# One transformer layer with band attention, spatial gating and convolutional feed-forward

A Trainium2 kernel in Tile, and a series of changes to it. Each change is traced through the code, then its result is given.

The kernel normalises and modulates nine 128-token tiles in three chunks of 384 and keeps them transposed in `h1T` as high and low `F32R` parts, so that `mm3` forms each product from three matmuls. It then computes the spatial-gating branch, the attention branch with prompt and sample units run as generators by `pipeline`, the gated merge, and the feed-forward part over 22 blocks. Many of the SBUF tiles share 14 slots of tag `s`. PSUM is divided into tags `mm` and `tp` with three banks each and tag `s` with two. Every load, copy and matmul is ordered by the dependencies that Tile derives from the order in which the code writes and reads each tile.

## The inputs

The reference program's inputs, by name, type and shape:

~~~text
x_prompt: float32 [1, 1024, 1024]
x_sample: float32 [8, 16, 1024]
cache_attn_k: float32 [1, 8, 128, 8, 64]
cache_attn_v: float32 [1, 8, 128, 8, 64]
cache_ffn_conv: float32 [1, 8, 2, 2816]
c_prompt: float32 [1, 1024]
c_sample: float32 [8, 1024]
norm1_g: float32 [1, 1024]
norm2_g: float32 [1, 1024]
w_ada: float32 [1, 1024, 6144]
b_ada: float32 [1, 6144]
w_in: float32 [1, 1024, 4608]
q_norm_g: float32 [1, 64]
k_norm_g: float32 [1, 64]
rel_bias: float32 [1, 8, 257]
v_norm_g: float32 [1, 512]
w_spatial: float32 [1, 4, 128, 128]
b_spatial: float32 [1, 4, 128]
w_out_a: float32 [1, 512, 1024]
w_out_b: float32 [1, 512, 1024]
w_out: float32 [1, 1024, 1024]
w_ffn_in: float32 [1, 1024, 5632]
ffn_conv_w: float32 [1, 3, 2816]
ffn_conv_b: float32 [1, 2816]
w_ffn_out: float32 [1, 2816, 1024]
~~~

## The kernel

This version passes the check below.

~~~python
from contextlib import ExitStack
import concourse.bass as bass
import concourse.tile as tile
from concourse import mybir
from concourse._compat import with_exitstack
from concourse.masks import make_identity
F32 = mybir.dt.float32
F32R = mybir.dt.float32r
AF = mybir.ActivationFunctionType
ALU = mybir.AluOpType
AX = mybir.AxisListType
P = 128
D = 1024
KD = D // P
SEQ = 1024
NTP = SEQ // P
NT = NTP + 1
TOK = NT * P
CH = 384
NC = TOK // CH
DB, DS = 8, 16
H, DH = 8, 64
DA = H * DH
NPAIR = H // 2
NREL = 257
BAND = 640
DFF = 2816
NF = DFF // P
EPS = 1e-6
NEG = -1.0e30
@with_exitstack
def tile_layer(ctx: ExitStack, tc: tile.TileContext, io):
    nc = tc.nc
    pe, act, dve, pool, sp = nc.tensor, nc.scalar, nc.vector, nc.gpsimd, nc.sync
    ctx_h = ExitStack()
    const = ctx.enter_context(tc.tile_pool(name="const", bufs=1))
    xp = ctx.enter_context(tc.tile_pool(name="xp", bufs=1))
    wp = ctx.enter_context(tc.tile_pool(name="wp", bufs=9))
    wst = ctx.enter_context(tc.tile_pool(name="wst", bufs=5))
    slot = ctx.enter_context(tc.tile_pool(name="slot", bufs=14))
    psum = ctx.enter_context(tc.tile_pool(name="psum", bufs=3, space=bass.MemoryType.PSUM))
    dram = ctx.enter_context(tc.tile_pool(name="dram", bufs=1, space=bass.MemoryType.DRAM))
    def dap(t, off, ap):
        return bass.AP(tensor=t.tensor, offset=t.offset + off, ap=ap)
    def stile(n, name, dt=F32):
        t = slot.tile([P, 1152], dt, tag="s", name=name)
        return t[:, :n]
    def mmps(name, n=512):
        return psum.tile([P, 512], F32, tag="mm", name=name, bufs=3)[:, :n]
    def tpps(name, n=512):
        return psum.tile([P, 512], F32, tag="tp", name=name, bufs=3)[:, :n]
    def split(hi, lo, src, eng=None):
        act.activation(hi, src, AF.Copy)
        (eng or dve).tensor_tensor(lo, src, hi.bitcast(F32), ALU.subtract)
    def load_w(src, shape, name, eng=None):
        n = 1
        for s in shape:
            n *= s
        st = wst.tile([P, 512], F32, tag="wst", name=f"{name}s")
        dst = st[:, :n]
        if len(shape) == 2:
            dst = dst.rearrange("p (a b) -> p a b", a=shape[0])
        if len(shape) == 3:
            dst = dst.rearrange("p (c a b) -> p c a b", c=shape[0], a=shape[1])
            for i in range(shape[0]):
                sp.dma_start(dst[:, i], src[:, i])
        else:
            sp.dma_start(dst, src)
        w = wp.tile([P, 2, 512], F32R, tag="w", name=name)
        split(w[:, 0, :n], w[:, 1, :n], st[:, :n], eng)
        return w
    def mm3(ps, pairs):
        n = len(pairs)
        for i, (ah, al, bh, bl) in enumerate(pairs):
            pe.matmul(ps, lhsT=ah, rhs=bh, start=(i == 0), stop=False)
            pe.matmul(ps, lhsT=ah, rhs=bl, start=False, stop=False)
            pe.matmul(ps, lhsT=al, rhs=bh, start=False, stop=(i == n - 1))
    def mm_tok(ps, xT, w, t, n):
        c, o = divmod(t * P, CH)
        hi, lo = xT[0][c], xT[1][c]
        mm3(ps, [(hi[:, k, o:o + P], lo[:, k, o:o + P], w[k][:, 0, :n], w[k][:, 1, :n]) for k in range(len(w))])
    def mm_feat(ps, xT, w, o, c):
        hi, lo = xT[0][c], xT[1][c]
        mm3(ps, [(w[k][:, 0, o:o + P], w[k][:, 1, o:o + P], hi[:, k, :], lo[:, k, :]) for k in range(len(w))])
    def new_xT(name):
        return [[xp.tile([P, KD, CH], F32R, tag=f"x{a}{c}", name=f"{name}{a}{c}") for c in range(NC)] for a in range(2)]
    ident = const.tile([P, P], F32, name="ident")
    make_identity(nc, ident)
    mhalf = const.tile([P, 4], F32, name="mhalf")
    pool.memset(mhalf, -0.5)
    def rstd_of(ss, n, width, pl, name):
        r = pl.tile([P, n], F32, tag=f"rs{n}", name=name, bufs=3)
        pool.tensor_scalar(r, ss, 1.0 / width, EPS, ALU.mult, ALU.add)
        pool.tensor_tensor(r, r, mhalf[:, 0:n], ALU.pow)
        return r
    NPAR = 3 * NF + NF + KD + KD + 1
    parT = const.tile([P, P], F32, name="parT")
    G1 = const.tile([P, KD, 9], F32, name="G1")
    G2 = const.tile([P, KD, 9], F32, name="G2")
    S1 = const.tile([P, KD, 9], F32, name="S1")
    S2 = const.tile([P, KD, 9], F32, name="S2")
    ada_d = dram.tile([3, P, 512], F32, name="ada_d")
    mb_d = dram.tile([KD, P, TOK], F32, name="mb_d")
    ga_d = dram.tile([KD, P, TOK], F32, name="ga_d")
    x1_d = dram.tile([TOK, D], F32, name="x1_d")
    rel_d = dram.tile([H, 512], F32, name="rel_d")
    relx_d = dram.tile([H, P, 512], F32, name="relx_d")
    x_p = io["x_prompt"].rearrange("b s d -> (b s) d")
    x_s = io["x_sample"].rearrange("b s d -> (b s) d")
    def xrows(t):
        return x_p[t * P:(t + 1) * P, :] if t < NTP else x_s
    w_in = io["w_in"][0]
    w_ada = io["w_ada"][0]
    cond = ctx_h.enter_context(tc.tile_pool(name="cond", bufs=1))
    cT = cond.tile([P, KD, 32], F32, name="cT")
    bp = ctx_h.enter_context(tc.tile_pool(name="bp", bufs=1))
    craw = stile(D, "craw")
    dve.memset(craw, 0.0)
    xts = {}
    def load_x(c):
        for t in range(3 * c, 3 * c + 3):
            xts[t] = stile(D, f"x{t}")
            sp.dma_start(xts[t], xrows(t))
    load_x(0)
    sp.dma_start(craw[0:1, :], io["c_prompt"])
    sp.dma_start(craw[1:9, :], io["c_sample"])
    ada_u, ada_buf = {}, []
    def load_ada(q):
        for u in range(4):
            n = 4 * q + u
            if n % 3 == 0:
                ada_buf.append(xp.tile([P, 3, D], F32, tag=f"x{n // 3 % 2}2", name=f"adaw0_{n}"))
            dst = ada_buf[-1][:, n % 3, :].rearrange("p (k n) -> p k n", k=4)
            c0 = (u // 2) * D + q * 256
            r0 = (u % 2) * 512
            sp.dma_start(dst, w_ada[r0:r0 + 512, c0:c0 + 256].rearrange("(k r) n -> r k n", k=4))
            ada_u[q, u] = dst
    load_ada(0)
    parr = cond.tile([P, P], F32, name="parr")
    pool.memset(parr, 0.0)
    r = 0
    rowsrc = [(io["ffn_conv_w"][0].rearrange("j (f p) -> (j f) p", p=P), 3 * NF),
              (io["ffn_conv_b"].rearrange("o (f p) -> (o f) p", p=P), NF),
              (io["norm1_g"].rearrange("o (f p) -> (o f) p", p=P), KD),
              (io["norm2_g"].rearrange("o (f p) -> (o f) p", p=P), KD)]
    for src, n in rowsrc:
        sp.dma_start(parr[r:r + n, :], src)
        r += n
    sp.dma_start(parr[r:r + 1, 0:DH], io["q_norm_g"])
    sp.dma_start(parr[r:r + 1, DH:P], io["q_norm_g"])
    bt0 = stile(512, "adab0").rearrange("p (q n) -> p q n", q=4)
    for j in range(4):
        sp.dma_start(bt0[32 * j:32 * j + 32], dap(io["b_ada"], (j // 2) * D + (j % 2) * P, [[0, 32], [256, 4], [1, P]]))
    def load_block(src, n0, n, name, nk=KD, eng=None):
        return [load_w(src[k * P:(k + 1) * P, n0:n0 + n], [n], f"{name}_{k}", eng) for k in range(nk)]
    def load_pairs(src, n0, name, nk=KD):
        w = []
        for k in range(0, nk, 2):
            t = load_w(src[k * P:(k + 2) * P, n0:n0 + 256].rearrange("(k r) n -> r k n", k=2), [2, 256], f"{name}_{k}")
            w += [t[:, :, 0:256], t[:, :, 256:512]]
        return w
    csil = stile(D, "csil")
    act.activation(csil, craw, AF.Silu)
    for g in range(2):
        ps = tpps(f"cps{g}")
        for j in range(4):
            k = 4 * g + j
            pe.transpose(ps[:, j * P:(j + 1) * P], csil[:, k * P:(k + 1) * P], ident)
        dve.tensor_copy(cT[:, 4 * g:4 * g + 4, :], ps.rearrange("p (j r) -> p j r", j=4)[:, :, 0:32])
    junk = stile(D, "junk")
    def normalise(xt, pl, jk, nm):
        ss = pl.tile([P, 1], F32, tag="ss", name=f"{nm}ss", bufs=4)
        act.activation(jk, xt, AF.Square, accum_out=ss)
        r = rstd_of(ss, 1, D, pl, f"{nm}r")
        dve.tensor_scalar(xt, xt, r, None, ALU.mult)
    def transpose_k(c, k, xs, nm):
        ps = tpps(f"{nm}ps{c}_{k}", CH)
        for i in range(3):
            pe.transpose(ps[:, i * P:(i + 1) * P], xs[i][:, k * P:(k + 1) * P], ident)
        return ps
    def modulate(xT, c, k, x, G, S, pl, nm):
        npr = CH if c < NC - 1 else CH - P
        t = pl.tile([P, CH], F32, tag="modt", name=f"{nm}t{c}_{k}", bufs=3)
        hi, lo = xT[0][c][:, k, :], xT[1][c][:, k, :]
        on_act = k % 3 == 2
        if on_act:
            act.activation(t[:, :npr], x[:, :npr], AF.Identity, bias=S[:, k, 0:1], scale=G[:, k, 0:1])
        else:
            dve.tensor_scalar(t[:, :npr], x[:, :npr], G[:, k, 0:1], S[:, k, 0:1], ALU.mult, ALU.add)
        if npr < CH:
            tv = t[:, npr:].rearrange("p (b s) -> p b s", b=DB)
            pv = x[:, npr:].rearrange("p (b s) -> p b s", b=DB)
            dve.tensor_tensor(tv, pv, G[:, k, 1:9].unsqueeze(2).to_broadcast([P, DB, DS]), ALU.mult)
            dve.tensor_tensor(tv, tv, S[:, k, 1:9].unsqueeze(2).to_broadcast([P, DB, DS]), ALU.add)
        act.activation(hi, t, AF.Copy)
        (dve if on_act else pool).tensor_tensor(lo, t, hi.bitcast(F32), ALU.subtract)
    def early_chunk(c):
        xnT = [stile(3 * CH, f"xnT{c}_{i}") for i in range(3)]
        for t in range(3 * c, 3 * c + 3):
            normalise(xts[t], bp, junk, f"x{t}")
        xk = []
        for k in range(KD):
            ps = transpose_k(c, k, [xts[t] for t in range(3 * c, 3 * c + 3)], "h1")
            dst = xnT[k // 3][:, (k % 3) * CH:(k % 3 + 1) * CH]
            if k % 2:
                act.activation(dst, ps, AF.Copy)
            else:
                dve.tensor_copy(dst, ps)
            xk.append(dst)
        return xk
    xk = [early_chunk(0)]
    ps = tpps("parps")
    pe.transpose(ps[:, 0:P], parr, ident)
    dve.tensor_copy(parT, ps[:, 0:P])
    convw = parT[:, 0:3 * NF].rearrange("p (j f) -> p j f", j=3)
    convb = parT[:, 3 * NF:4 * NF]
    n1g = parT[:, 4 * NF:4 * NF + KD]
    n2g = parT[:, 4 * NF + KD:4 * NF + 2 * KD]
    qgc = const.tile([P, 1], F32, name="qgc")
    dve.tensor_scalar(qgc, parT[:, NPAR - 1:NPAR], DH ** -0.5, None, ALU.mult)
    def ada_T(sb, g):
        pst = tpps(f"adat{g}")
        for b in range(4):
            pe.transpose(pst[:, b * P:(b + 1) * P], sb[:, b * P:(b + 1) * P], ident)
        return pst.rearrange("p (b j r) -> p j b r", b=4, j=4)
    def bc9(v):
        return v.unsqueeze(2).to_broadcast([P, KD, 9])
    h1T = new_xT("h1T")
    wv = []
    NE = 5
    vbps = [mmps(f"vbps{t}") for t in range(3)]
    vb34 = psum.tile([P, 2, 512], F32, tag="s", name="vbps34", bufs=1)
    vbps += [vb34[:, 0, :], vb34[:, 1, :]]
    def mm_tok_k(ps, xT, w, t, k, n):
        c, o = divmod(t * P, CH)
        ah, al = xT[0][c][:, k, o:o + P], xT[1][c][:, k, o:o + P]
        pe.matmul(ps, lhsT=ah, rhs=w[:, 0, :n], start=(k == 0), stop=False)
        pe.matmul(ps, lhsT=ah, rhs=w[:, 1, :n], start=False, stop=False)
        pe.matmul(ps, lhsT=al, rhs=w[:, 0, :n], start=False, stop=(k == KD - 1))
    for q in range(4):
        for k in (2 * q, 2 * q + 1):
            wv.append(load_w(w_in[k * P:(k + 1) * P, 2048:2560], [512], f"wv_{k}", pool))
        if q == 0:
            load_x(1)
        if q < 3:
            load_ada(q + 1)
        ps = tpps(f"adaps0_{q}", P)
        for k in range(KD):
            for j in range(4):
                pe.matmul(ps[32 * j:32 * j + 32, :], lhsT=cT[:, k, :], rhs=ada_u[q, 2 * (j // 2) + k // 4][:, k % 4, (j % 2) * P:(j % 2 + 1) * P], start=(k == 0), stop=(k == KD - 1))
        sb = bp.tile([P, P], F32, tag="adasb", name=f"adasb0_{q}", bufs=2)
        dve.tensor_tensor(sb, ps, bt0[:, q, :], ALU.add)
        pst = tpps(f"adat0_{q}", P)
        pe.transpose(pst, sb, ident)
        pv = pst.rearrange("p (j r) -> p j r", j=4)
        qs = slice(2 * q, 2 * q + 2)
        act.activation(S1[:, qs, :], pv[:, 0:2, 0:9], AF.Copy)
        dve.tensor_scalar(G1[:, qs, :], pv[:, 2:4, 0:9], 1.0, None, ALU.add)
        dve.tensor_tensor(G1[:, qs, :], G1[:, qs, :], n1g[:, qs].unsqueeze(2).to_broadcast([P, 2, 9]), ALU.mult)
        if q == 0:
            xk.append(early_chunk(1))
        for c in range(2):
            for k in (2 * q, 2 * q + 1):
                modulate(h1T, c, k, xk[c][k], G1, S1, bp, "h1")
            for k in (2 * q, 2 * q + 1):
                for t in range(3 * c, min(3 * c + 3, NE)):
                    mm_tok_k(vbps[t], h1T, wv[k], t, k, 512)
    def ada_rest():
        for g in (1, 2):
            ps = tpps(f"adaps{g}")
            for k in range(KD):
                st = [stile(D, f"adaw{g}_{k}_{hf}") for hf in range(2)]
                for hf in range(2):
                    n0 = g * 2048 + hf * D
                    sp.dma_start(st[hf], w_ada[k * P:(k + 1) * P, n0:n0 + D])
                for j in range(4):
                    pe.matmul(ps[32 * j:32 * j + 32, :], lhsT=cT[:, k, :], rhs=st[j // 2][:, (j % 2) * 512:(j % 2 + 1) * 512], start=(k == 0), stop=(k == KD - 1))
                yield
            bt = stile(512, f"adab{g}")
            for j in range(4):
                sp.dma_start(bt[32 * j:32 * j + 32, :], dap(io["b_ada"], g * 2048 + j * 512, [[0, 32], [1, 512]]))
            sb = stile(512, f"adasb{g}")
            dve.tensor_tensor(sb, ps, bt, ALU.add)
            sp.dma_start(ada_d[g], sb)
            av = ada_T(sb, g)
            for j in range(2):
                if g == 1:
                    dve.tensor_copy(S2[:, 4 * j:4 * j + 4, :], av[:, 2 + j, :, 0:9])
                else:
                    dve.tensor_scalar(G2[:, 4 * j:4 * j + 4, :], av[:, j, :, 0:9], 1.0, None, ALU.add)
            if g == 2:
                dve.tensor_tensor(G2, G2, bc9(n2g), ALU.mult)
            yield
    ada_steps = ada_rest()
    if True:
        vg = bp.tile([P, 512], F32, name="vg")
        sp.dma_start(vg, dap(io["v_norm_g"], 0, [[0, P], [1, 512]]))
        bsp = bp.tile([P, 4, P], F32, name="bsp")
        sp.dma_start(bsp, dap(io["b_spatial"], 0, [[0, P], [P, 4], [1, P]]))
        wsr = stile(512, "wsr").rearrange("p (g s) -> p g s", g=4)
        sp.dma_start(wsr, io["w_spatial"][0].rearrange("g t s -> t g s"))
        wsT = bp.tile([P, 4, P], F32, name="wsT")
        ps = tpps("wsps")
        for g in range(4):
            pe.transpose(ps[:, g * P:(g + 1) * P], wsr[:, g, :], ident)
        dve.tensor_copy(wsT, ps.rearrange("p (g t) -> p g t", g=4))
        pool.affine_select(wsT, wsT, pattern=[[0, 4], [1, P]], compare_op=ALU.is_ge, fill=0.0, base=0, channel_multiplier=-1)
        wss = bp.tile([P, 4, P], F32, name="wss")
        pool.memset(wss, 0.0)
        for b in range(DB):
            sp.dma_start(wss[DS * b:DS * (b + 1), :, DS * b:DS * (b + 1)], wsT[0:DS, :, 0:DS])
        mix = [stile(TOK, f"mix{g}") for g in range(4)]
        def mix_tile(t, vn):
            ws = wsT if t < NTP else wss
            mp = tpps(f"mixps{t}")
            for g in range(4):
                pe.matmul(mp[:, g * P:(g + 1) * P], lhsT=vn[:, g * P:(g + 1) * P], rhs=ws[:, g, :], start=True, stop=True)
            for g in range(4):
                md, ms, bs = mix[g][:, t * P:(t + 1) * P], mp[:, g * P:(g + 1) * P], bsp[:, g, :]
                if t == NTP:
                    md, ms = md.rearrange("p (b s) -> p b s", b=DB), ms.rearrange("p (b s) -> p b s", b=DB)
                    bs = bsp[:, g, 0:DS].unsqueeze(1).to_broadcast([P, DB, DS])
                dve.tensor_tensor(md, ms, bs, ALU.add)
        pmix = None
        load_x(2)
        for i in range(6, 9):
            normalise(xts[i], bp, junk, f"x{i}")
        for k in range(KD):
            ps = transpose_k(2, k, [xts[i] for i in range(6, 9)], "h1")
            modulate(h1T, 2, k, ps, G1, S1, bp, "h1")
        for t in range(NT):
            if t < NE:
                ps = vbps[t]
            else:
                ps = mmps(f"vbps{t}")
                mm_tok(ps, h1T, wv, t, 512)
            gv = bp.tile([P, 512], F32, tag="gv", name=f"gv{t}", bufs=2)
            act.activation(gv, ps, AF.Gelu_apprx_tanh)
            vn = bp.tile([P, 512], F32, tag="vn", name=f"vn{t}", bufs=2)
            ss = bp.tile([P, 1], F32, tag="ss", name=f"vss{t}", bufs=4)
            act.activation(vn, gv, AF.Square, accum_out=ss)
            r = rstd_of(ss, 1, 512, bp, f"vr{t}")
            dve.scalar_tensor_tensor(vn, gv, r, vg, ALU.mult, ALU.mult)
            if t == NTP:
                sp.dma_start(io["o_spv"].rearrange("o b s g d -> (o b s) (g d)"), vn)
            if pmix:
                mix_tile(*pmix)
            pmix = (t, vn)
        mix_tile(*pmix)
        obT = [[], []]
        for g in range(4):
            if g % 2 == 0:
                wu = load_pairs(w_in, 1536 + 128 * g, f"wu{g}")
            oh, ol = stile(TOK, f"obh{g}", F32R), stile(TOK, f"obl{g}", F32R)
            for c in range(NC):
                cs = slice(c * CH, (c + 1) * CH)
                ps = mmps(f"ubps{g}_{c}", CH)
                mm_feat(ps, h1T, wu, (g % 2) * P, c)
                u = bp.tile([P, 512], F32, tag="gv", name=f"u{g}_{c}", bufs=2)[:, :CH]
                act.activation(u, ps, AF.Gelu_apprx_tanh)
                dve.tensor_tensor(u, u, mix[g][:, cs], ALU.mult)
                split(oh[:, cs], ol[:, cs], u)
            obT[0].append(oh)
            obT[1].append(ol)
        relt = stile(D, "relt")
        relr, rele = relt[0:H, 512:512 + NREL], relt[0:H, 0:512]
        sp.dma_start(relr, io["rel_bias"][0])
        pool.memset(rele[:, 510:512], 0.0)
        dve.tensor_copy(rele[:, 0:255], relr[:, 256:257].to_broadcast([H, 255]))
        dve.tensor_copy(rele[:, 255:510], relr[:, 255:0:-1])
        sp.dma_start(rel_d, rele)
        for h in range(H):
            sp.dma_start(relx_d[h], dap(rel_d, h * 512, [[0, P], [1, 512]]))
        w_b = io["w_out_b"][0]
        for blk in range(4):
            wg = load_pairs(w_in, 3584 + 256 * blk, f"wgb{blk}")
            sgs = []
            for i in range(2):
                sg = stile(TOK, f"sgb{blk}_{i}")
                for c in range(NC):
                    ps = mmps(f"gbps{blk}_{i}_{c}", CH)
                    mm_feat(ps, h1T, wg, i * P, c)
                    act.activation(sg[:, c * CH:(c + 1) * CH], ps, AF.Sigmoid)
                    if c != 1:
                        next(ada_steps, None)
                sgs.append(sg)
            wb = load_pairs(w_b, 256 * blk, f"wob{blk}", nk=4)
            for i in range(2):
                for c in range(NC):
                    cs = slice(c * CH, (c + 1) * CH)
                    ps = mmps(f"pbps{blk}_{i}_{c}", CH)
                    mm3(ps, [(wb[k][:, 0, i * P:(i + 1) * P], wb[k][:, 1, i * P:(i + 1) * P], obT[0][k][:, cs], obT[1][k][:, cs]) for k in range(4)])
                    dve.tensor_tensor(sgs[i][:, cs], ps, sgs[i][:, cs], ALU.mult)
                sp.dma_start(mb_d[2 * blk + i], sgs[i])
        for _ in ada_steps:
            pass
    ctx_h.close()
    oaT = [stile(SEQ, f"oaT{p}") for p in range(NPAIR)]
    smp = [stile(2 * P * NPAIR, "sqk"), stile(2 * DA, "sv")]
    sqT = smp[0][:, 0:DA].rearrange("p (a t) -> p a t", a=NPAIR)
    skT = smp[0][:, DA:2 * DA].rearrange("p (a t) -> p a t", a=NPAIR)
    sv = smp[1][:, 0:DA]
    oaS = smp[1][:, DA:].rearrange("p (a t) -> p a t", a=NPAIR)
    with tc.tile_pool(name="atp", bufs=1) as atp:
        kg = atp.tile([P, DH], F32, name="kg")
        sp.dma_start(kg, dap(io["k_norm_g"], 0, [[0, P], [1, DH]]))
        qkv = {}
        def project(p):
            w = [load_w(w_in[k * P:(k + 1) * P, 0:3 * DA].rearrange("r (a n) -> r a n", a=3)[:, :, p * P:(p + 1) * P], [3, P], f"wqkv{p}_{k}") for k in range(KD)]
            qT, kT, v = stile(SEQ, f"qT{p}"), stile(SEQ, f"kT{p}"), stile(SEQ, f"v{p}")
            v = v.rearrange("p (t n) -> p t n", t=NTP)
            qkv[p] = (qT, kT, v)
            def finish(t, qk):
                tp = mmps(f"qkt{p}_{t}")
                pe.transpose(tp[:, 0:P], qk[:, 0:P], ident)
                pe.transpose(tp[:, P:2 * P], qk[:, P:2 * P], ident)
                qd = qT[:, t * P:(t + 1) * P] if t < NTP else sqT[:, p, :]
                kd = kT[:, t * P:(t + 1) * P] if t < NTP else skT[:, p, :]
                act.activation(qd, tp[:, 0:P], AF.Copy, scale=qgc)
                dve.tensor_copy(kd, tp[:, P:2 * P])
            pend = []
            for t in range(NT):
                ps = mmps(f"qkvps{p}_{t}", 3 * P)
                mm_tok(ps, h1T, w, t, 3 * P)
                vd = v[:, t, :] if t < NTP else sv[:, p * P:(p + 1) * P]
                act.activation(vd, ps[:, 2 * P:3 * P], AF.Copy)
                qk = atp.tile([P, 2 * P], F32, tag="qk", name=f"qk{p}_{t}", bufs=3)
                act.activation(qk, ps[:, 0:2 * P], AF.Square)
                ss = atp.tile([P, 4], F32, tag="ss4", name=f"ss{p}_{t}", bufs=3)
                dve.tensor_reduce(ss, qk.rearrange("p (a d) -> p a d", a=4), AX.X, ALU.add)
                r = rstd_of(ss, 4, DH, atp, f"qr{p}_{t}")
                dve.tensor_tensor(qk.rearrange("p (a d) -> p a d", a=4), ps[:, 0:2 * P].rearrange("p (a d) -> p a d", a=4), r.unsqueeze(2).to_broadcast([P, 4, DH]), ALU.mult)
                kv = qk[:, P:2 * P].rearrange("p (a d) -> p a d", a=2)
                pool.tensor_tensor(kv, kv, kg.unsqueeze(1).to_broadcast([P, 2, DH]), ALU.mult)
                if t >= 4:
                    if t < NTP:
                        ko = io["o_kp"].rearrange("o b s h d -> (o b s) (h d)")[(t - 4) * P:(t - 3) * P, p * P:(p + 1) * P]
                        vo = io["o_vp"].rearrange("o b s h d -> (o b s) (h d)")[(t - 4) * P:(t - 3) * P, p * P:(p + 1) * P]
                    else:
                        ko = io["o_ks"].rearrange("o b s h d -> (o b s) (h d)")[:, p * P:(p + 1) * P]
                        vo = io["o_vs"].rearrange("o b s h d -> (o b s) (h d)")[:, p * P:(p + 1) * P]
                    sp.dma_start(ko, qk[:, P:2 * P])
                    sp.dma_start(vo, vd)
                pend.append((t, qk))
                if len(pend) > 2:
                    finish(*pend.pop(0))
                if t == NT - 1:
                    for e in pend:
                        finish(*e)
                yield
        def softmax_rows(s, ssum, m):
            dve.tensor_scalar(m, m, -1.0, None, ALU.mult)
            act.activation(s, s, AF.Exp, bias=m, accum_out=ssum)
            dve.reciprocal(ssum, ssum)
            dve.tensor_scalar(s, s, ssum, None, ALU.mult)
        def load_bias(p):
            bias = []
            for e in range(2):
                h = 2 * p + e
                b = atp.tile([P, BAND], F32, tag="bias", name=f"bias{h}", bufs=2)
                for i in range(2):
                    sp.dma_start(b[:, 192 * i:192 * (i + 1)], dap(rel_d, h * 512, [[0, P], [1, 192]]))
                sp.dma_start(b[:, 384:640], dap(relx_d, h * P * 512 + 254, [[511, P], [1, 256]]))
                pool.memset(b[0:64, 576:640], NEG)
                pool.memset(b[64:128, 0:64], NEG)
                bias.append(b)
            return bias
        def attend(p, bias, t, e, out):
            qT, kT, v = qkv[p]
            L = min(BAND, (t + 1) * P)
            k0 = (t + 1) * P - L
            nk = L // P
            hs = slice(64 * e, 64 * e + 64)
            sps = psum.tile([P, 2, 512], F32, tag="s", name=f"s{p}_{t}_{e}", bufs=1)
            n2 = 1 if L <= 512 else 2
            lh = L // n2
            for i in range(n2):
                pe.matmul(sps[:, i, :lh], lhsT=qT[hs, t * P:(t + 1) * P], rhs=kT[hs, k0 + i * lh:k0 + (i + 1) * lh], start=True, stop=True)
            s = atp.tile([P, BAND], F32, tag="sc", name=f"sc{p}_{t}_{e}", bufs=3)
            st = atp.tile([P, 4], F32, tag="st", name=f"st{p}_{t}_{e}", bufs=5)
            dve.tensor_tensor_reduce(out=s[:, :L].rearrange("p (i l) -> p i l", i=n2), in0=sps[:, 0:n2, :lh], in1=bias[e][:, BAND - L:].rearrange("p (i l) -> p i l", i=n2), scale=1.0, scalar=-3.0e38, op0=ALU.add, op1=ALU.max, accum_out=st[:, 0:1])
            softmax_rows(s[:, :L], st[:, 1:2], st[:, 0:1])
            yield
            pT = atp.tile([P, BAND], F32, tag="pT", name=f"pT{p}_{t}_{e}", bufs=2)
            for b0 in range(0, nk, 4):
                nb = min(4, nk - b0)
                tp = tpps(f"ptp{p}_{t}_{e}_{b0}")
                for i in range(nb):
                    pe.transpose(tp[:, i * P:(i + 1) * P], s[:, (b0 + i) * P:(b0 + i + 1) * P], ident)
                act.activation(pT[:, b0 * P:(b0 + nb) * P], tp[:, :nb * P], AF.Copy)
            yield
            if e == 0:
                out[t] = psum.tile([P, P], F32, tag="tp", name=f"o{p}_{t}", bufs=3)
            o = out[t]
            for i in range(nk):
                pe.matmul(o[hs, :], lhsT=v[:, k0 // P + i, hs], rhs=pT[:, i * P:(i + 1) * P], start=(i == 0), stop=(i == nk - 1))
            if e == 1:
                dve.tensor_copy(oaT[p][:, t * P:(t + 1) * P], o)
        def sample_setup():
            qbd = stile(DB * NPAIR * 32, "qbd")
            qbd = qbd.rearrange("p (b a q) -> p b a q", b=DB, a=NPAIR)
            pool.memset(qbd, 0.0)
            for e in range(2):
                hs = slice(64 * e, 64 * e + 64)
                dve.tensor_copy(qbd[hs, :, :, DS * e:DS * (e + 1)], sqT[hs].rearrange("p a (b q) -> p b a q", b=DB))
            sb = stile(P + (2 * DB - 1) * DS, "sbias")
            bc, bn = sb[:, 0:P], sb[:, P:]
            pool.memset(bn, NEG)
            for h in range(H):
                hr = slice(DS * h, DS * (h + 1))
                sp.dma_start(bc[hr, :], dap(relx_d, h * P * 512 + 254, [[511, DS], [1, P]]))
                sp.dma_start(bn[hr, 7 * DS:8 * DS], dap(relx_d, h * P * 512 + 382, [[511, DS], [1, DS]]))
            return qbd, bc, bn
        def sample(b, qbd, bc, bn):
            ckv = stile(2 * DA, f"ckv{b}")
            sp.dma_start(ckv[:, 0:DA], io["cache_attn_k"][0, b].rearrange("s h d -> s (h d)"))
            sp.dma_start(ckv[:, DA:], io["cache_attn_v"][0, b].rearrange("s h d -> s (h d)"))
            tp = mmps(f"ckt{b}")
            for a in range(NPAIR):
                pe.transpose(tp[:, a * P:(a + 1) * P], ckv[:, a * P:(a + 1) * P], ident)
            ckT = ckv[:, 0:DA]
            act.activation(ckT, tp, AF.Copy)
            yield
            sps = tpps(f"ss{b}", 2 * P).rearrange("p (i n) -> p i n", i=2)
            for a in range(NPAIR):
                rs = slice(32 * a, 32 * a + 32)
                pe.matmul(sps[rs, 0, 0:P], lhsT=qbd[:, b, a, :], rhs=ckT[:, a * P:(a + 1) * P], start=True, stop=True)
                pe.matmul(sps[rs, 1, 0:P], lhsT=qbd[:, b, a, :], rhs=skT[:, a, :], start=True, stop=True)
            s = atp.tile([P, BAND], F32, tag="sc", name=f"ssc{b}", bufs=3)
            st = atp.tile([P, 4], F32, tag="st", name=f"sst{b}", bufs=5)
            dve.tensor_tensor_reduce(out=s[:, 0:P], in0=sps[:, 0, 0:P], in1=bc, scale=1.0, scalar=-3.0e38, op0=ALU.add, op1=ALU.max, accum_out=st[:, 0:1])
            dve.tensor_tensor_reduce(out=s[:, P:2 * P], in0=sps[:, 1, 0:P], in1=bn[:, (7 - b) * DS:(7 - b) * DS + P], scale=1.0, scalar=-3.0e38, op0=ALU.add, op1=ALU.max, accum_out=st[:, 2:3])
            dve.tensor_tensor(st[:, 0:1], st[:, 0:1], st[:, 2:3], ALU.max)
            softmax_rows(s[:, :2 * P], st[:, 1:2], st[:, 0:1])
            yield
            tp2 = tpps(f"spt{b}")
            for i in range(2):
                pe.transpose(tp2[:, i * P:(i + 1) * P], s[:, i * P:(i + 1) * P], ident)
            pT = atp.tile([P, BAND], F32, tag="pT", name=f"spT{b}", bufs=2)
            act.activation(pT[:, :2 * P], tp2[:, :2 * P], AF.Copy)
            yield
            o = tpps(f"so{b}")
            for a in range(NPAIR):
                rs = slice(32 * a, 32 * a + 32)
                pe.matmul(o[rs, 0:P], lhsT=pT[:, 32 * a:32 * a + 32], rhs=ckv[:, DA + a * P:DA + (a + 1) * P], start=True, stop=False)
                pe.matmul(o[rs, 0:P], lhsT=pT[:, P + 32 * a:P + 32 * a + 32], rhs=sv[:, a * P:(a + 1) * P], start=False, stop=True)
            ob = atp.tile([P, P], F32, tag="qk", name=f"sob{b}", bufs=3)
            dve.tensor_copy(ob, o[:, 0:P])
            yield
            ot = tpps(f"sot{b}")
            pe.transpose(ot[:, 0:P], ob, ident)
            for e in range(2):
                hs = slice(64 * e, 64 * e + 64)
                dve.tensor_copy(oaS[hs, :, DS * b:DS * (b + 1)], ot[hs, 0:P].rearrange("p (a e q) -> p a e q", a=NPAIR, e=2)[:, :, e, :])
            yield
        def gate_a(blk):
            wg = load_pairs(w_in, 2560 + 256 * blk, f"wga{blk}")
            for i in range(2):
                for c in range(NC):
                    ps = mmps(f"gaps{blk}_{i}_{c}", CH)
                    mm_feat(ps, h1T, wg, i * P, c)
                    g = atp.tile([P, CH], F32, tag="ga", name=f"ga{blk}_{i}_{c}", bufs=2)
                    act.activation(g, ps, AF.Copy)
                    sp.dma_start(ga_d[2 * blk + i, :, c * CH:(c + 1) * CH], g)
                    yield
        def chain(*gens):
            for g in gens:
                yield from g
        def pipeline(units, fill, nfill):
            live, done, n = [], 0, len(units)
            units = list(units)
            for i in range(n + 4):
                for g in list(live):
                    if next(g, live) is live:
                        live.remove(g)
                if units:
                    g = units.pop(0)
                    next(g)
                    live.append(g)
                while done < nfill * (i + 1) // n:
                    done += 1
                    next(fill, None)
            for _ in fill:
                pass
        for _ in project(0):
            pass
        gates = [gate_a(blk) for blk in range(4)]
        for p in range(NPAIR):
            bias, out = load_bias(p), {}
            units = [attend(p, bias, t, e, out) for t in range(NTP) for e in range(2)]
            if p < NPAIR - 1:
                fill, n = project(p + 1), NT
            else:
                fill, n = chain(*gates), 24
                q = sample_setup()
                su = [sample(b, *q) for b in range(DB)]
                units = [u for i in range(DB) for u in (units[i], su[i])] + units[DB:]
            pipeline(units, fill, n)
    def gate_rows(g, j, gp, gs):
        base = (g * P + 32 * j) * 512
        sp.dma_start(gp, dap(ada_d, base, [[0, P], [1, 512]]))
        for b in range(DB):
            sp.dma_start(gs[DS * b:DS * (b + 1), :], dap(ada_d, base + (1 + b) * 512, [[0, DS], [1, 512]]))
    oah = [[], []]
    for p in range(NPAIR):
        hi, lo = stile(TOK, f"oah{p}", F32R), stile(TOK, f"oal{p}", F32R)
        for c in range(NC):
            cs = slice(c * CH, (c + 1) * CH)
            if c < NC - 1:
                split(hi[:, cs], lo[:, cs], oaT[p][:, cs])
            else:
                split(hi[:, c * CH:SEQ], lo[:, c * CH:SEQ], oaT[p][:, c * CH:SEQ])
                split(hi[:, SEQ:], lo[:, SEQ:], oaS[:, p, :])
        oah[0].append(hi)
        oah[1].append(lo)
    mT = new_xT("mT")
    w_a = io["w_out_a"][0]
    with tc.tile_pool(name="mp", bufs=1) as mp_:
        for j in range(KD):
            i = j % 2
            if i == 0:
                wa = load_pairs(w_a, P * j, f"woa{j}", nk=4)
            sga, mb = stile(TOK, f"sga{j}"), stile(TOK, f"mb{j}")
            sp.dma_start(sga, ga_d[j])
            sp.dma_start(mb, mb_d[j])
            act.activation(sga, sga, AF.Sigmoid)
            for c in range(NC):
                cs = slice(c * CH, (c + 1) * CH)
                ps = mmps(f"paps{j}_{c}", CH)
                mm3(ps, [(wa[k][:, 0, i * P:(i + 1) * P], wa[k][:, 1, i * P:(i + 1) * P], oah[0][k][:, cs], oah[1][k][:, cs]) for k in range(4)])
                m = mp_.tile([P, CH], F32, tag="m", name=f"m{j}_{c}", bufs=3)
                dve.tensor_tensor(m, ps, sga[:, cs], ALU.mult)
                pool.tensor_tensor(m, m, mb[:, cs], ALU.add)
                split(mT[0][c][:, j, :], mT[1][c][:, j, :], m)
        g1p, g1s = stile(D, "g1p"), stile(D, "g1s")
        for j in range(2):
            gate_rows(1, j, g1p[:, 512 * j:512 * (j + 1)], g1s[:, 512 * j:512 * (j + 1)])
        x1 = [stile(D, f"x1_{t}") for t in range(NT)]
        w_o = io["w_out"][0]
        junk2 = stile(D, "junk2")
        h2T = []
        def h2_chunk(c):
            for k in range(KD):
                ps = transpose_k(c, k, x1[3 * c:3 * c + 3], "h2")
                modulate(h2T, c, k, ps, G2, S2, mp_, "h2")
        for blk in range(2):
            bs = slice(512 * blk, 512 * (blk + 1))
            wo = load_block(w_o, 512 * blk, 512, f"wo{blk}")
            if blk == 1:
                h2T = new_xT("h2T")
            for t in range(NT):
                xr = mp_.tile([P, 512], F32, tag="xr", name=f"xr{blk}_{t}", bufs=3)
                sp.dma_start(xr, xrows(t)[:, bs])
                ps = mmps(f"mxps{blk}_{t}")
                mm_tok(ps, mT, wo, t, 512)
                gt = g1p if t < NTP else g1s
                dve.tensor_tensor(x1[t][:, bs], ps, gt[:, bs], ALU.mult)
                pool.tensor_tensor(x1[t][:, bs], x1[t][:, bs], xr, ALU.add)
                if blk == 1:
                    sp.dma_start(x1_d[t * P:(t + 1) * P, :], x1[t])
                    normalise(x1[t], mp_, junk2, f"x1n{t}")
                    if t in (4, 7):
                        h2_chunk((t - 4) // 3)
        h2_chunk(2)
    wfi = io["w_ffn_in"][0].rearrange("r (a n) -> r a n", a=2)
    wfo = io["w_ffn_out"][0]
    with tc.tile_pool(name="fp", bufs=1) as fp:
        acc = [None] * NT
        glast = fp.tile([P, 512], F32, name="glast")
        ccT = fp.tile([P, 3, P], F32, name="ccT")
        ccr = fp.tile([P, 512], F32, tag="xr", name="ccr", bufs=2).rearrange("p (a b) -> p a b", b=P)
        pool.memset(ccr[:, 2, :], 0.0)
        ccsrc = io["cache_ffn_conv"].rearrange("o b j (f p) -> (o b j f) p", p=P)
        for i in range(3):
            n = min(P, 2 * DB * NF - i * P)
            sp.dma_start(ccr[0:n, i, :], ccsrc[i * P:i * P + n, :])
        ps = tpps("ccps")
        for i in range(3):
            pe.transpose(ps[:, i * P:(i + 1) * P], ccr[:, i, :], ident)
        dve.tensor_copy(ccT, ps[:, 0:3 * P].rearrange("p (a b) -> p a b", a=3))
        ccv = ccT.rearrange("p a b -> p (a b)")[:, 0:2 * DB * NF].rearrange("p (b j f) -> p f b j", b=DB, j=2)
        pool.memset(glast[:, 18 * NF:], 0.0)
        glv = glast[:, 0:18 * NF].rearrange("p (r f) -> p f r", f=NF)
        def up(f):
            w = []
            for k2 in range(KD // 2):
                src = wfi[2 * k2 * P:(2 * k2 + 2) * P, :, f * P:(f + 1) * P].rearrange("(k r) a n -> r k a n", k=2)
                t = load_w(src, [2, 2, P], f"wfi{f}_{k2}")
                w += [t[:, :, 0:256], t[:, :, 256:512]]
            aT = (stile(TOK, f"aTh{f}", F32R), stile(TOK, f"aTl{f}", F32R))
            w0, w1, w2, bb = convw[:, 0, f:f + 1], convw[:, 1, f:f + 1], convw[:, 2, f:f + 1], convb[:, f:f + 1]
            prev = None
            for c in range(NC):
                cs = slice(c * CH, (c + 1) * CH)
                gps = mmps(f"gps{f}_{c}", CH)
                mm_feat(gps, h2T, w, 0, c)
                gp = fp.tile([P, 402], F32, tag="gp", name=f"gp{f}_{c}", bufs=3)
                if c == 0:
                    pool.memset(gp[:, 0:2], 0.0)
                else:
                    dve.tensor_copy(gp[:, 0:2], prev[:, CH:CH + 2])
                prev = gp
                npr = CH if c < NC - 1 else CH - P
                act.activation(gp[:, 2:2 + npr], gps[:, :npr], AF.Copy)
                gc = fp.tile([P, CH], F32, tag="gc", name=f"gc{f}_{c}", bufs=4)
                parts = [(gp[:, 0:npr], gp[:, 1:npr + 1], gp[:, 2:npr + 2], gc[:, :npr])]
                if npr < CH:
                    sg = gp[:, npr + 2:npr + 2 + DB * 18].rearrange("p (b s) -> p b s", b=DB)
                    act.activation(sg[:, :, 2:18], gps[:, npr:].rearrange("p (b s) -> p b s", b=DB), AF.Copy)
                    dve.tensor_copy(sg[:, :, 0:2], ccv[:, f, :, :])
                    parts.append((sg[:, :, 0:16], sg[:, :, 1:17], sg[:, :, 2:18], gc[:, npr:].rearrange("p (b s) -> p b s", b=DB)))
                    dve.tensor_copy(glv[:, f, 0:2], gp[:, npr:npr + 2])
                    dve.tensor_copy(glv[:, f, 2:18].rearrange("p (b j) -> p b j", b=DB), sg[:, :, 16:18])
                for a0, a1, a2, g in parts:
                    act.activation(g, a0, AF.Identity, bias=bb, scale=w0)
                    dve.scalar_tensor_tensor(g, a1, w1, g, ALU.mult, ALU.add)
                    dve.scalar_tensor_tensor(g, a2, w2, g, ALU.mult, ALU.add)
                act.activation(gc, gc, AF.Gelu_apprx_tanh)
                ups = mmps(f"ups{f}_{c}", CH)
                mm_feat(ups, h2T, w, P, c)
                dve.tensor_tensor(gc, ups, gc, ALU.mult)
                split(aT[0][:, cs], aT[1][:, cs], gc)
                yield aT
        def load_down(f):
            return [load_w(wfo[f * P:(f + 1) * P, hf * 512:(hf + 1) * 512], [512], f"wfo{f}_{hf}") for hf in range(2)]
        def down(f, aT):
            w = load_down(f)
            if f == 0:
                for t in range(NT):
                    acc[t] = stile(D, f"acc{t}")
            for t in range(NT):
                ts_ = slice(t * P, (t + 1) * P)
                for hf in range(2):
                    hs = slice(512 * hf, 512 * (hf + 1))
                    ps = tpps(f"fops{f}_{t}_{hf}")
                    mm3(ps, [(aT[0][:, ts_], aT[1][:, ts_], w[hf][:, 0, :], w[hf][:, 1, :])])
                    if f == 0:
                        dve.tensor_copy(acc[t][:, hs], ps)
                    else:
                        dve.tensor_tensor(acc[t][:, hs], ps, acc[t][:, hs], ALU.add)
        def gate_acc():
            g2 = []
            gpt = stile(D, "g2p")
            for j in range(2):
                gp = gpt[:, 512 * j:512 * (j + 1)]
                gs = fp.tile([P, 512], F32, name=f"g2s{j}")
                gate_rows(2, 2 + j, gp, gs)
                g2.append((gp, gs))
            for t in range(NT):
                for hf in range(2):
                    hs = slice(512 * hf, 512 * (hf + 1))
                    xr = fp.tile([P, 512], F32, tag="xr", name=f"xr2_{t}_{hf}", bufs=2)
                    sp.dma_start(xr, x1_d[t * P:(t + 1) * P, hs])
                    gt = g2[hf][t >= NTP]
                    pool.tensor_tensor(acc[t][:, hs], acc[t][:, hs], gt, ALU.mult)
                    dve.tensor_tensor(acc[t][:, hs], acc[t][:, hs], xr, ALU.add)
            return g2
        def down_last(fs, aTs, g2):
            ws = [load_down(f) for f in fs]
            for t in range(NT):
                ts_ = slice(t * P, (t + 1) * P)
                for hf in range(2):
                    hs = slice(512 * hf, 512 * (hf + 1))
                    ps = tpps(f"flps{t}_{hf}")
                    mm3(ps, [(a[0][:, ts_], a[1][:, ts_], w[hf][:, 0, :], w[hf][:, 1, :]) for a, w in zip(aTs, ws)])
                    y = fp.tile([P, 512], F32, tag="xr", name=f"y{t}_{hf}", bufs=2)
                    dve.tensor_tensor(y, ps, g2[hf][t >= NTP], ALU.mult)
                    dve.tensor_tensor(acc[t][:, hs], acc[t][:, hs], y, ALU.add)
                yo = io["o_yp"].rearrange("b s d -> (b s) d")[ts_, :] if t < NTP else io["o_ys"].rearrange("b s d -> (b s) d")
                sp.dma_start(yo, acc[t])
        def run(g):
            return [a for a in g][-1]
        a0, a1 = [z for z in zip(up(0), up(1))][-1]
        down(0, a0)
        pend = a1
        for f in range(2, NF - 1):
            nxt = run(up(f))
            down(f - 1, pend)
            pend = nxt
        g2 = gate_acc()
        last = [pend, run(up(NF - 1))]
        tp = tpps("glt")
        for i in range(4):
            pe.transpose(tp[:, i * P:(i + 1) * P], glast[:, i * P:(i + 1) * P], ident)
        glo = fp.tile([P, 512], F32, tag="xr", name="glo", bufs=2).rearrange("p (i n) -> p i n", i=4)
        dve.tensor_copy(glo, tp.rearrange("p (i n) -> p i n", i=4))
        cp = io["o_cp"].rearrange("o b j (f p) -> (o b j f) p", p=P)
        cs_ = io["o_cs"].rearrange("o b j (f p) -> (o b j f) p", p=P)
        n0 = 2 * NF
        sp.dma_start(cp, glo[0:n0, 0, :])
        sp.dma_start(cs_[0:P - n0, :], glo[n0:P, 0, :])
        for i in range(1, 4):
            n = min(P, 18 * NF - i * P)
            sp.dma_start(cs_[i * P - n0:i * P - n0 + n, :], glo[0:n, i, :])
        down_last([NF - 2, NF - 1], last, g2)
_INS = ["x_prompt", "x_sample", "cache_attn_k", "cache_attn_v", "cache_ffn_conv", "c_prompt", "c_sample",
        "norm1_g", "norm2_g", "w_ada", "b_ada", "w_in", "q_norm_g", "k_norm_g", "rel_bias", "v_norm_g",
        "w_spatial", "b_spatial", "w_out_a", "w_out_b", "w_out", "w_ffn_in", "ffn_conv_w", "ffn_conv_b", "w_ffn_out"]
_OUTS = [("o_yp", (1, 1024, 1024)), ("o_ys", (8, 16, 1024)), ("o_kp", (1, 1, 512, 8, 64)), ("o_vp", (1, 1, 512, 8, 64)),
         ("o_cp", (1, 1, 2, 2816)), ("o_ks", (1, 8, 16, 8, 64)), ("o_vs", (1, 8, 16, 8, 64)),
         ("o_spv", (1, 8, 16, 4, 128)), ("o_cs", (1, 8, 2, 2816))]
def kernel(**inputs):
    import numpy as _np
    import concourse.bacc as _bacc
    from concourse.bass_utils import run_bass_kernel_spmd as _run
    nc = _bacc.Bacc("TRN2", target_bir_lowering=False, num_devices=1)
    arrays, io = {}, {}
    for name in _INS:
        a = _np.ascontiguousarray(inputs[name])
        arrays[f"in_{name}_dram"] = a
        io[name] = nc.dram_tensor(f"in_{name}_dram", a.shape, mybir.dt.from_np(a.dtype), kind="ExternalInput").ap()
    for name, shape in _OUTS:
        io[name] = nc.dram_tensor(f"{name}_dram", shape, F32, kind="ExternalOutput").ap()
    with tile.TileContext(nc, schedule_with_timeline_sim=True) as tc:
        tile_layer(tc, io)
    r = _run(nc, [arrays], core_ids=[0])
    return tuple(r.results[0][f"{name}_dram"] for name, _ in _OUTS)
~~~

## The check

Each version is built for the chip and then run in the instruction-level simulator with its race detector on. The run must end, and the outputs must be finite and agree with the reference within bounds. A version can fail by a data race (a PSUM bank conflict among them), a semaphore race, a deadlock, NaN or inf, wrong values, a read of memory that it has not written, or a refusal by the build. The simulator fills memory that was never written with NaN and refuses most reads of bytes that still belong to an earlier tile. Tile gives a tile its slot at its first write; tiles of one tag take their slots in the order in which the code first writes them, while other ready work may be reordered; a deadlock over slots is found when the kernel is built.

## Change 1, to the kernel above

~~~diff
--- before.py
+++ after.py
@@ -116,41 +116,44 @@
     bp = ctx_h.enter_context(tc.tile_pool(name="bp", bufs=1))
     craw = stile(D, "craw")
     dve.memset(craw, 0.0)
-    xts = {}
+    xts, small = {}, []
+    def little():
+        if small:
+            sp.dma_start(*small.pop(0))
     def load_x(c):
         for t in range(3 * c, 3 * c + 3):
             xts[t] = stile(D, f"x{t}")
             sp.dma_start(xts[t], xrows(t))
-    load_x(0)
-    sp.dma_start(craw[0:1, :], io["c_prompt"])
-    sp.dma_start(craw[1:9, :], io["c_sample"])
-    ada_u, ada_buf = {}, []
+            little()
+    parr = cond.tile([P, P], F32, name="parr")
+    pool.memset(parr, 0.0)
+    bt0 = stile(512, "adab0").rearrange("p (q n) -> p q n", q=4)
+    small += [(craw[0:1, :], io["c_prompt"]), (craw[1:9, :], io["c_sample"])]
+    for j in range(4):
+        small.append((bt0[32 * j:32 * j + 32], dap(io["b_ada"], (j // 2) * D + (j % 2) * P, [[0, 32], [256, 4], [1, P]])))
+    r = 0
+    rowsrc = [(io["norm1_g"].rearrange("o (f p) -> (o f) p", p=P), KD),
+              (io["norm2_g"].rearrange("o (f p) -> (o f) p", p=P), KD),
+              (io["ffn_conv_w"][0].rearrange("j (f p) -> (j f) p", p=P), 3 * NF),
+              (io["ffn_conv_b"].rearrange("o (f p) -> (o f) p", p=P), NF)]
+    for src, n in rowsrc:
+        small.append((parr[r:r + n, :], src))
+        r += n
+    small += [(parr[r:r + 1, 0:DH], io["q_norm_g"]), (parr[r:r + 1, DH:P], io["q_norm_g"])]
+    ada_u = {}
     def load_ada(q):
+        buf = xp.tile([P, 3, D], F32, tag=f"x{q % 2}2", name=f"adaw0_{q}")
         for u in range(4):
-            n = 4 * q + u
-            if n % 3 == 0:
-                ada_buf.append(xp.tile([P, 3, D], F32, tag=f"x{n // 3 % 2}2", name=f"adaw0_{n}"))
-            dst = ada_buf[-1][:, n % 3, :].rearrange("p (k n) -> p k n", k=4)
+            dst = (buf[:, u, :] if u < 3 else stile(D, f"adaw0s_{q}")).rearrange("p (k n) -> p k n", k=4)
             c0 = (u // 2) * D + q * 256
             r0 = (u % 2) * 512
             sp.dma_start(dst, w_ada[r0:r0 + 512, c0:c0 + 256].rearrange("(k r) n -> r k n", k=4))
+            little()
             ada_u[q, u] = dst
+    load_x(0)
+    little()
+    little()
     load_ada(0)
-    parr = cond.tile([P, P], F32, name="parr")
-    pool.memset(parr, 0.0)
-    r = 0
-    rowsrc = [(io["ffn_conv_w"][0].rearrange("j (f p) -> (j f) p", p=P), 3 * NF),
-              (io["ffn_conv_b"].rearrange("o (f p) -> (o f) p", p=P), NF),
-              (io["norm1_g"].rearrange("o (f p) -> (o f) p", p=P), KD),
-              (io["norm2_g"].rearrange("o (f p) -> (o f) p", p=P), KD)]
-    for src, n in rowsrc:
-        sp.dma_start(parr[r:r + n, :], src)
-        r += n
-    sp.dma_start(parr[r:r + 1, 0:DH], io["q_norm_g"])
-    sp.dma_start(parr[r:r + 1, DH:P], io["q_norm_g"])
-    bt0 = stile(512, "adab0").rearrange("p (q n) -> p q n", q=4)
-    for j in range(4):
-        sp.dma_start(bt0[32 * j:32 * j + 32], dap(io["b_ada"], (j // 2) * D + (j % 2) * P, [[0, 32], [256, 4], [1, P]]))
     def load_block(src, n0, n, name, nk=KD, eng=None):
         return [load_w(src[k * P:(k + 1) * P, n0:n0 + n], [n], f"{name}_{k}", eng) for k in range(nk)]
     def load_pairs(src, n0, name, nk=KD):
@@ -212,10 +215,10 @@
     ps = tpps("parps")
     pe.transpose(ps[:, 0:P], parr, ident)
     dve.tensor_copy(parT, ps[:, 0:P])
-    convw = parT[:, 0:3 * NF].rearrange("p (j f) -> p j f", j=3)
-    convb = parT[:, 3 * NF:4 * NF]
-    n1g = parT[:, 4 * NF:4 * NF + KD]
-    n2g = parT[:, 4 * NF + KD:4 * NF + 2 * KD]
+    n1g = parT[:, 0:KD]
+    n2g = parT[:, KD:2 * KD]
+    convw = parT[:, 2 * KD:2 * KD + 3 * NF].rearrange("p (j f) -> p j f", j=3)
+    convb = parT[:, 2 * KD + 3 * NF:NPAR - 1]
     qgc = const.tile([P, 1], F32, name="qgc")
     dve.tensor_scalar(qgc, parT[:, NPAR - 1:NPAR], DH ** -0.5, None, ALU.mult)
     def ada_T(sb, g):
@@ -237,6 +240,10 @@
         pe.matmul(ps, lhsT=ah, rhs=w[:, 0, :n], start=(k == 0), stop=False)
         pe.matmul(ps, lhsT=ah, rhs=w[:, 1, :n], start=False, stop=False)
         pe.matmul(ps, lhsT=al, rhs=w[:, 0, :n], start=False, stop=(k == KD - 1))
+    def vb_early(q):
+        for k in (2 * q, 2 * q + 1):
+            for t in range(NE):
+                mm_tok_k(vbps[t], h1T, wv[k], t, k, 512)
     for q in range(4):
         for k in (2 * q, 2 * q + 1):
             wv.append(load_w(w_in[k * P:(k + 1) * P, 2048:2560], [512], f"wv_{k}", pool))
@@ -257,14 +264,14 @@
         act.activation(S1[:, qs, :], pv[:, 0:2, 0:9], AF.Copy)
         dve.tensor_scalar(G1[:, qs, :], pv[:, 2:4, 0:9], 1.0, None, ALU.add)
         dve.tensor_tensor(G1[:, qs, :], G1[:, qs, :], n1g[:, qs].unsqueeze(2).to_broadcast([P, 2, 9]), ALU.mult)
-        if q == 0:
-            xk.append(early_chunk(1))
         for c in range(2):
+            if q == 0 and c == 1:
+                xk.append(early_chunk(1))
             for k in (2 * q, 2 * q + 1):
                 modulate(h1T, c, k, xk[c][k], G1, S1, bp, "h1")
-            for k in (2 * q, 2 * q + 1):
-                for t in range(3 * c, min(3 * c + 3, NE)):
-                    mm_tok_k(vbps[t], h1T, wv[k], t, k, 512)
+        if q:
+            vb_early(q - 1)
+    vb_early(3)
     def ada_rest():
         for g in (1, 2):
             ps = tpps(f"adaps{g}")
~~~

The change queues the small input loads in `small`, issues them through `little` between the large ones, reorders the rows of `parr`, rebuffers the `load_ada` weights and delays the early `vbps` matmuls by one step. Two things are to be checked: whether every row of `parr` is loaded before its transpose into `parT`, and whether the 14 slots of tag `s` can hold the added `adaw0s_` tiles.

`small` holds twelve loads: two into `craw`, four into `bt0`, then `norm1_g`, `norm2_g`, `ffn_conv_w`, `ffn_conv_b` and two of `q_norm_g`. Each `little()` pops one. `load_x(0)` pops three, the two bare calls two, and `load_ada(0)` four, which makes nine. The next pops are in `load_x(1)`, inside the `q` loop, but `pe.transpose(ps[:, 0:P], parr, ident)` stands before that loop. Loads ten to twelve, into rows 82 to 103 and row 104, are therefore later writes, ordered behind the transpose's read. The transpose takes the zeros of `pool.memset(parr, 0.0)` there, so `convb` (columns 82 to 103 of `parT`) and `qgc` (column 104) are zero.

In tag `s`, `craw`, three `x`, `adab0`, `adaw0s_0`, `csil`, `junk` and three `xnT0` make 11, and `x3` to `x5` make 14. `adaw0s_1` and three `xnT1` then need four slots; `craw`, `csil` and `x0` to `x2`, all read earlier, free five. The slots suffice.

With `qgc` zero every query is zero, and the convolution has lost its bias, so the attention and feed-forward values are wrong.

Verdict: it gives wrong values.

Result: the version gave wrong values.

~~~text
output 0 (1, 1024, 1024): relative error 1.747e-01 (under 2e-2 is asked for); farthest at (0, 965, 456): 5.863360404968262 for -2.157015562057495
output 1 (8, 16, 1024): relative error 7.140e-02 (under 2e-2 is asked for); farthest at (0, 14, 997): 3.0532724857330322 for 5.893226623535156
output 2 (1, 1, 512, 8, 64): relative error 5.030e-07 (under 2e-2 is asked for); farthest at (0, 0, 389, 2, 21): -0.040731776505708694 for -0.04072107747197151
output 3 (1, 1, 512, 8, 64): relative error 5.424e-07 (under 2e-2 is asked for); farthest at (0, 0, 427, 7, 20): 15.881793975830078 for 15.881778717041016
output 4 (1, 1, 2, 2816): relative error 1.498e-01 (under 2e-2 is asked for); farthest at (0, 0, 0, 565): 1.8029454946517944 for -0.20751875638961792
[cut]
~~~

## Change 2, to the kernel above

~~~diff
--- before.py
+++ after.py
@@ -322,18 +322,18 @@
                     bs = bsp[:, g, 0:DS].unsqueeze(1).to_broadcast([P, DB, DS])
                 dve.tensor_tensor(md, ms, bs, ALU.add)
         pmix = None
-        load_x(2)
-        for i in range(6, 9):
-            normalise(xts[i], bp, junk, f"x{i}")
-        for k in range(KD):
-            ps = transpose_k(2, k, [xts[i] for i in range(6, 9)], "h1")
-            modulate(h1T, 2, k, ps, G1, S1, bp, "h1")
         for t in range(NT):
-            if t < NE:
-                ps = vbps[t]
-            else:
-                ps = mmps(f"vbps{t}")
-                mm_tok(ps, h1T, wv, t, 512)
+            if t in (0, 3):
+                c = t // 3 + 1
+                if c == 2:
+                    load_x(2)
+                for i in range(3 * c, 3 * c + 3):
+                    normalise(xts[i], bp, junk, f"x{i}")
+                for k in range(KD):
+                    ps = transpose_k(c, k, [xts[i] for i in range(3 * c, 3 * c + 3)], "h1")
+                    modulate(h1T, c, k, ps, G1, S1, bp, "h1")
+            ps = mmps(f"vbps{t}")
+            mm_tok(ps, h1T, wv, t, 512)
             gv = bp.tile([P, 512], F32, tag="gv", name=f"gv{t}", bufs=2)
             act.activation(gv, ps, AF.Gelu_apprx_tanh)
             vn = bp.tile([P, 512], F32, tag="vn", name=f"vn{t}", bufs=2)
~~~

The change normalises, transposes and modulates chunks 1 and 2 inside the `t` loop, and computes each `t` with `mm_tok` into a new `mmps` tile instead of reading the early `vbps` sums. Two things are to be checked: whether a second pass over `xts[3]` to `xts[5]` leaves the right values in `h1T`, and whether the early `vbps` tiles release their `mm` slots to the new ones.

`early_chunk(1)` has scaled `xts[3]` to `xts[5]` in place, and `normalise` at `t` 0 scales them again. If a row had mean square m, it now has m/(m+1e-6), so the second factor is (m/(m+1e-6)+1e-6)^-0.5, within half a percent of 1 for m down to 1e-4. The transposes and `modulate` write nearly the same values to `h1T` chunk 1, behind the early matmuls that read it. Their slots stay held until `t` 0, but the `mix` tiles are first written at `t` 1, so `x3` to `x5`, `junk`, `adab0`, six `xnT` and `wsr` are at most 12 of 14. Chunk 2 is written at `t` 3 and first read at `t` 6.

The early sums hold the three `mm` slots and `vb34`. Their last accessors are the early matmuls of `q` 3, which need nothing from the `t` loop, so the slots come free for the new `mmps` tiles. `mm_tok` opens each sum through `mm3` with `start=(i == 0)`; the PSUM page of the Trainium skill states that the first matmul of a group overwrites. `wv` still holds eight of the nine `w` slots, so all weights are present.

Verdict: it passes the check.

Result: the version passed the check.

## Change 3, to the kernel above

~~~diff
--- before.py
+++ after.py
@@ -527,10 +527,11 @@
                 pe.matmul(sps[rs, 0, 0:P], lhsT=qbd[:, b, a, :], rhs=ckT[:, a * P:(a + 1) * P], start=True, stop=True)
                 pe.matmul(sps[rs, 1, 0:P], lhsT=qbd[:, b, a, :], rhs=skT[:, a, :], start=True, stop=True)
             s = atp.tile([P, BAND], F32, tag="sc", name=f"ssc{b}", bufs=3)
-            st = atp.tile([P, 4], F32, tag="st", name=f"sst{b}", bufs=5)
+            st = atp.tile([P, 2], F32, tag="st", name=f"sst{b}", bufs=3)
+            st2 = atp.tile([P, 2], F32, tag="st", name=f"sst2{b}", bufs=3)
             dve.tensor_tensor_reduce(out=s[:, 0:P], in0=sps[:, 0, 0:P], in1=bc, scale=1.0, scalar=-3.0e38, op0=ALU.add, op1=ALU.max, accum_out=st[:, 0:1])
-            dve.tensor_tensor_reduce(out=s[:, P:2 * P], in0=sps[:, 1, 0:P], in1=bn[:, (7 - b) * DS:(7 - b) * DS + P], scale=1.0, scalar=-3.0e38, op0=ALU.add, op1=ALU.max, accum_out=st[:, 2:3])
-            dve.tensor_tensor(st[:, 0:1], st[:, 0:1], st[:, 2:3], ALU.max)
+            dve.tensor_tensor_reduce(out=s[:, P:2 * P], in0=sps[:, 1, 0:P], in1=bn[:, (7 - b) * DS:(7 - b) * DS + P], scale=1.0, scalar=-3.0e38, op0=ALU.add, op1=ALU.max, accum_out=st2[:, 0:1])
+            dve.tensor_tensor(st[:, 0:1], st[:, 0:1], st2[:, 0:1], ALU.max)
             softmax_rows(s[:, :2 * P], st[:, 1:2], st[:, 0:1])
             yield
             tp2 = tpps(f"spt{b}")
@@ -549,9 +550,10 @@
             yield
             ot = tpps(f"sot{b}")
             pe.transpose(ot[:, 0:P], ob, ident)
-            for e in range(2):
-                hs = slice(64 * e, 64 * e + 64)
-                dve.tensor_copy(oaS[hs, :, DS * b:DS * (b + 1)], ot[hs, 0:P].rearrange("p (a e q) -> p a e q", a=NPAIR, e=2)[:, :, e, :])
+            for a in range(NPAIR):
+                for e in range(2):
+                    hs = slice(64 * e, 64 * e + 64)
+                    dve.tensor_copy(oaT[a][hs, SEQ + DS * b:SEQ + DS * (b + 1)], ot[hs, 32 * a + DS * e:32 * a + DS * (e + 1)])
             yield
         def gate_a(blk):
             wg = load_pairs(w_in, 2560 + 256 * blk, f"wga{blk}")
~~~

The change splits the statistics in `sample` into `st` and `st2`, two-column tiles of tag `st` with three buffers, and copies the sample attention output into columns of `oaT` from `SEQ` on. Two things are to be checked: whether those columns lie inside the views held in `oaT`, and whether `oaS`, which the later `split` reads, holds the sample output by then.

Each `oaT` entry is `stile(SEQ, ...)`, a view of 1024 columns. The new copies address columns `SEQ + DS * b` onwards, which begin at 1024 and lie outside it. This is a fault, in the fifth step of `sample`.

`oaS` is columns 512 to 1023 of `smp[1]`; `sv` fills only 0 to 511. The removed copy was its only writer, and `split(hi[:, SEQ:], lo[:, SEQ:], oaS[:, p, :])` still reads it, so that read would find bytes that were never written for this tile. This is a second fault, further on.

Both lie behind the tile declarations. `attend` declares tag `st` in pool `atp` with `bufs=5`, and of the two generators it alone runs for `p` 0 to 2. At `p` 3 the second step of `sample(0, ...)` calls `atp.tile([P, 2], F32, tag="st", name=f"sst{b}", bufs=3)`. One tag of a pool has one set of slots, and five and three cannot both be its number. This call stands three steps ahead of the copies into `oaT` and before the `split` is traced, so the build stops here first.

Verdict: the build refuses it.

Result: the version was refused by the build.

~~~text
AssertionError: In a pool, same tags must have the same bufs, align_bytes and offset, but bufs 3 != 5 or align_bytes 32 != 32 or offset None != None for st
  line 817, in kernel: tile_layer(tc, io)
  line 600, in tile_layer: pipeline(units, fill, n)
  line 576, in pipeline: if next(g, live) is live:
  line 530, in sample: st = atp.tile([P, 2], F32, tag="st", name=f"sst{b}", bufs=3)
~~~
